# A change to a kernel

A Trainium2 kernel in raw Bass. Each change is traced through the code before it is run; then its result is given, and at the end why.

## The inputs

From the reference program:

~~~python
D_MODEL = 1024
BATCH = 1
SEQ = 1024
DEPTH = 1
DEC_BATCH = 8
DEC_SEQ = 4
PAST_LEN = 1024
PAGE_SIZE = 128
N_HEADS = 8
HEAD_DIM = 64
KV_HEADS = 4
ATT_WIDTH = N_HEADS * HEAD_DIM
IDX_HEADS = 8
IDX_DIM = 64
TOPK_MAX = 256
Q_BLOCK = 128
HG_HEADS = 4
HG_KDIM = 128
HG_VDIM = 128
HG_KWIDTH = HG_HEADS * HG_KDIM
HG_VWIDTH = HG_HEADS * HG_VDIM
HG_CHUNK = 64
D_FF = 2816
ROPE_THETA = 10000.0
NORM_EPS = 1e-6
_SEGMENTS = (ATT_WIDTH, KV_HEADS * HEAD_DIM, KV_HEADS * HEAD_DIM,
             IDX_HEADS * IDX_DIM, IDX_DIM, IDX_HEADS,
             HG_KWIDTH, HG_KWIDTH, HG_VWIDTH, HG_VWIDTH,
             D_MODEL, D_MODEL)
IN_COLS = sum(_SEGMENTS)
kernel_name = 'hybrid_dsa_hgrn2_macaron_step'
F32 = jnp.float32
~~~

The reference program's inputs, by name, type and shape:

~~~text
x_prompt: float32 [1, 1024, 1024]
x_sample: float32 [8, 4, 1024]
cache_k: float32 [1, 80, 128, 4, 64]
cache_v: float32 [1, 80, 128, 4, 64]
cache_idx_k: float32 [1, 80, 128, 64]
state_hgrn: float32 [1, 8, 4, 128, 128]
page_table: int32 [8, 8]
hg_lower_bound: float32 [2, 512]
ffn1_norm: float32 [1, 1024]
ffn1_w_gate: float32 [1, 1024, 2816]
ffn1_w_up: float32 [1, 1024, 2816]
ffn1_w_down: float32 [1, 2816, 1024]
mix_norm: float32 [1, 1024]
w_in: float32 [1, 1024, 5704]
q_norm: float32 [1, 64]
k_norm: float32 [1, 64]
hg_norm: float32 [1, 128]
w_branch_attn: float32 [1, 512, 1024]
w_branch_hgrn: float32 [1, 512, 1024]
w_out: float32 [1, 1024, 1024]
ffn2_norm: float32 [1, 1024]
ffn2_w_gate: float32 [1, 1024, 2816]
ffn2_w_up: float32 [1, 1024, 2816]
ffn2_w_down: float32 [1, 2816, 1024]
~~~

## The kernel

This version passes the check below. Parts that the changes do not touch are left out, as marked.

~~~python
import math
from contextlib import ExitStack
import numpy as np
import concourse.bass as bass
from concourse import mybir
from concourse.bass import DynSlice
F32 = mybir.dt.float32
F32R = mybir.dt.float32r
I32 = mybir.dt.int32
ACT = mybir.ActivationFunctionType
ALU = mybir.AluOpType
AX = mybir.AxisListType
P = 128
D = 1024
KD = D // P
SEQ = 1024
TILES = SEQ // P
TT = TILES + 1
DB, DT = 8, 4
NS = DB * DT
T = SEQ + NS
CH = 352
NCH = T // CH
TP = 1152
CHW = 384
CHUNK = [(0, 384), (384, 384), (768, 288)]
FF = 2816
NFF = FF // P
PAIRS = NFF // 2
EPS = 1e-6
UNIT = 1024
class Scope:
    retired = []
    def __init__(self, nc, tag):
        self.nc, self.tag, self.stack, self.sems, self.cleared = nc, tag, ExitStack(), [], []
        self.blocks = ExitStack()
    def __enter__(self):
        self.stack.__enter__()
        return self
    def __exit__(self, *a):
        self.blocks.close()
        for sem in self.cleared:
            self.nc.release_semaphore(sem)
            Scope.retired.remove(sem)
        Scope.retired.extend(self.sems)
        return self.stack.__exit__(*a)
    def sb(self, name, shape, dt=F32, side=None, align=32):
        return self.stack.enter_context(self.nc.sbuf_tensor(f"{self.tag}_{name}", shape, dt, side=side, align_bytes=align))
    def ps(self, name, shape, dt=F32):
        return self.stack.enter_context(self.nc.psum_tensor(f"{self.tag}_{name}", shape, dt))
    def sem(self, name):
        self.sems.append(self.nc.alloc_semaphore(name=f"{self.tag}_{name}"))
        return self.sems[-1]
    def block(self):
        return self.blocks.enter_context(self.nc.Block())
    def clear_retired(self, pool):
        for sem in Scope.retired:
            pool.sem_clear(sem)
        self.cleared = list(Scope.retired)
# ... lines 60 to 63 left out
def idle_products(nc, out, ident, count):
    for _ in range(count):
        nc.tensor.matmul(out, ident[:, :], ident[:, :], start=True, stop=True)
RAW = 3
# ... lines 68 to 70 left out
class EndRoom:
    def __init__(self, scope):
        self.square_sums = scope.sb("square_sums", [P, T])
        self.root = self.square_sums[:, 0:CHW]
        self.branches = scope.sb("branches", [P, 16 * T], F32R, align=512)
        self.gain = scope.sb("end_gain", [P, KD])
        weights = self.branches[:, 0:12 * UNIT].rearrange("p (a b) -> p a b", b=UNIT)
        self.whi, self.wlo = weights[:, 0:6, :], weights[:, 6:12, :]
        a = self.branches[:, 12 * UNIT:12 * UNIT + 4 * TP].rearrange("p (a b) -> p a b", b=TP)
        self.ahi, self.alo = a[:, 0:2, :], a[:, 2:4, :]
        self.loaded, self.gain_in = scope.sem("end_loaded"), scope.sem("end_gain_in")
        self.w_hi_done, self.w_lo_done = scope.sem("end_hi_done"), scope.sem("end_lo_done")
# ... lines 83 to 95 stand in the diff
            whi = s.sb("whi", [P, 6, UNIT], F32R)
            wlo = s.sb("wlo", [P, 6, UNIT], F32R)
            ahi = s.sb("ahi", [P, 2, TP], F32R)
            alo = s.sb("alo", [P, 2, TP], F32R)
            g = s.sb("gain", [P, KD])
        act_out = s.sb("silu", [P, 2, CHW])
        prod = s.sb("prod", [P, CHW])
        room = s.sb("room", [P, (KD + 1 if given else 12) * CHW])
        small = s.sb("small", [P, 4, TT])
        gu = s.ps("gu", [P, 2, 2, 512])
        dn = s.ps("dn", [P, 4, 512])
        if x_in is not None:
            rows = [room[:, n * D:(n + 1) * D] for n in range(3)]
            gain_rows = room[:, 3 * D:4 * D]
            junk = room[:, 4 * D:4 * D + D // 2].bitcast(mybir.dt.bfloat16)
            sq = room[:, 0:2 * CHW].rearrange("p (a b) -> p a b", a=2)
            full = room[:, 2 * CHW:10 * CHW].rearrange("p (a b) -> p a b", a=KD)
            root = room[:, 11 * CHW:12 * CHW]
        else:
# ... lines 115 to 121 stand in the diff
        logged, rooted, step, scaled = s.sem("logged"), s.sem("rooted"), s.sem("step"), s.sem("scaled")
        h_hi_done, h_lo_done = s.sem("h_hi_done"), s.sem("h_lo_done")
        raw_loaded = [s.sem(f"raw_loaded{n}") for n in range(RAW)]
        if given:
            w_hi_done, w_lo_done = given.w_hi_done, given.w_lo_done
        else:
            w_hi_done, w_lo_done = s.sem("w_hi_done"), s.sem("w_lo_done")
        gu_done, silu_done, prod_done = s.sem("gu_done"), s.sem("silu_done"), s.sem("prod_done")
# ... lines 130 to 149 left out
        def width(n):
            return P if n < TILES else NS
# ... lines 152 to 162 left out
        def _(sp):
            def load(i, u, wait=True):
                if wait:
                    sp.wait_ge(w_lo_done, 6 * i + u - RAW + 1)
                if u < 4:
                    src = gate_or_up(w_gate, w_up, i, u)
                    dst = raw[:, u % RAW, :].rearrange("p (k f) -> p k f", k=KD)
                else:
                    src = wd[DynSlice(2 * i + u - 4, 1)].rearrange("a p n -> (a p) n")
                    dst = raw[:, u % RAW, :]
                sp.dma_start(dst, src).then_inc(raw_loaded[u % RAW], 16)
            if x_in is not None:
                xp = x_in[0][0].rearrange("(n p) d -> n p d", p=P)
                xs = x_in[1].rearrange("b t d -> (b t) d")
                def load_row(n):
                    if n >= 3:
                        sp.wait_ge(y_turned, 2 * n - 4)
                    sp.dma_start(rows[n % 3][0:width(n), :], xp[n] if n < TILES else xs).then_inc(row_loaded[n % 3], 16)
                load_row(0)
                sp.dma_start(ident[:, :], constants).then_inc(ident_in, 16)
# ... lines 183 to 190 left out
                load(0, 3)
                for n in range(5, TT):
                    load_row(n)
                if next_gain is not None:
                    sp.dma_start(g[:, :], next_gain).then_inc(gain_in, 16)
                load(0, 4)
                load(0, 5)
            else:
                for u in range(4, 6):
                    load(0, u)
# ... lines 201 to 206 stand in the diff
                    sp.dma_start(x_out[:, :, cols(c)], xT[:, :, cols(c)]).then_inc(x_stored, 16)
                sp.wait_ge(x_stored, 16 * NCH)
            if y_out is not None:
                yp = y_out[0][0].rearrange("(n p) d -> n p d", p=P)
                ys = y_out[1].rearrange("b t d -> (b t) d")
                for n in range(TT):
                    sp.wait_ge(low_kept, n + 1)
                    sp.wait_ge(high_kept, n + 1)
                    sp.dma_start(yp[n] if n < TILES else ys, rows_out[n % 2][0:width(n), :]).then_inc(row_stored[n % 2], 16)
                for n in range(2):
                    sp.wait_ge(row_stored[n], 16 * ((TT + 1 - n) // 2))
        @block.gpsimd
        def _(pool):
            s.clear_retired(pool)
            def lo(i, u):
                pool.wait_ge(w_hi_done, 6 * i + u + 1)
                nc.gpsimd.tensor_tensor(wlo[:, u, :], raw[:, u % RAW, :], whi[:, u, :], ALU.subtract).then_inc(w_lo_done, 1)
            pool.wait_ge(w_lo_done, 4)
# ... lines 225 to 235 left out
            if next_gain is not None:
                pool.wait_ge(w_lo_done, 6 * PAIRS)
# ... lines 238 to 249 left out
        def _(act):
# ... lines 251 to 262 left out
            def keep_x_low(n):
                act.wait_ge(x_turned, 2 * n + 1)
                nc.scalar.activation(xT[:, 0:HALF, tokens(n)], dn[:, 0, :].rearrange("p (a b) -> p a b", b=P)[:, :, 0:width(n)],
                                     ACT.Copy).then_inc(x_low_kept, 1)
            def keep_y_hi(n):
                for h in range(2):
                    act.wait_ge(y_turned, 2 * n + h + 1)
                    nc.scalar.activation(hhi[:, h * HALF:(h + 1) * HALF, tokens(n)], dn[:, 2 + h, :].rearrange(
                        "p (a b) -> p a b", b=P)[:, :, 0:width(n)], ACT.Copy).then_inc(y_hi_kept, 1)
# ... lines 272 to 288 left out
            def h_hi(e, which=(0, 1)):
# ... lines 290 to 292 left out
                for h in which:
                    act.wait_ge(scaled, 2 * (e - E0) + h + 1)
                    k = slice(h * HALF, (h + 1) * HALF)
                    nc.scalar.activation(hhi[:, k, cols(c)], full[:, k, 0:size(c)], ACT.Copy).then_inc(h_hi_done, 1)
            def hi(i, u):
                if u < 4:
                    if not isinstance(i, int) or i:
                        act.wait_ge(gu_done, QS * i)
                elif not isinstance(i, int) or i:
                    act.wait_ge(down_done, OUTS_PER * i)
                act.wait_ge(raw_loaded[u % RAW], 32 * i + 16 * (u // RAW) + 16 - (16 * (2 if u % RAW == 0 else 1) if given else 0))
                nc.scalar.activation(whi[:, u, :], raw[:, u % RAW, :], ACT.Copy).then_inc(w_hi_done, 1)
# ... lines 305 to 393 left out
        def _(dve):
            steps = [0]
            def done(ins):
                ins.then_inc(step, 1)
                steps[0] += 1
                dve.wait_ge(step, steps[0])
# ... lines 400 to 583 left out
        def _(pe):
# ... lines 585 to 616 left out
            def sums(e):
                w = size(e % NCH)
                if e >= NCH:
# ... lines 620 to 622 left out
                    nc.tensor.matmul(dn[:, 3, 0:w], ones[:, :], total_sq[:, 0:w], start=True, stop=True).then_inc(summed, 1)
# ... lines 624 to 626 left out
            def gate_up(i, q, between=None):
                c, b = q // 2, q % 2
                if c == 0:
                    pe.wait_ge(w_lo_done, 6 * i + 2 * b + 2)
# ... lines 631 to 648 left out
            def down(i, j):
                c, k = j // KD, j % KD
                if j == 0:
                    pe.wait_ge(w_lo_done, 6 * i + 6)
# ... lines 653 to 714 left out
            if y_out is not None:
                n = 0
                for j in range(OUTS_PER):
                    down(LAST, j)
                    c = j // KD
                    if c and j % KD == 1 or j == OUTS_PER - 1:
                        while n < tiles_within(c - 1 if j < OUTS_PER - 1 else c):
                            turn_back(n)
                            n += 1
HD = 64
# ... lines 725 to 739 stand in the diff
    done(nc.vector.tensor_scalar(tmp, tmp, -0.5, 1.5, ALU.mult, ALU.add))
# ... lines 741 to 753 stand in the diff
        inv = s.sb("inv", [P, 4])
        root = s.sb("root", [P, 4])
        tmp = s.sb("tmp", [P, 4])
# ... lines 757 to 763 stand in the diff
        sn = s.sb("sn", [P, TT, HD])
        proj = s.ps("proj", [P, 4, 512])
# ... lines 766 to 772 stand in the diff
        turn_done, kept_done = s.sem("turn_done"), s.sem("kept_done")
        out_stored = [s.sem(f"out_stored{n}") for n in range(4)]
        stage_stored = [s.sem(f"stage_stored{n}") for n in range(2)]
# ... lines 776 to 789 stand in the diff
            return sum(1 for x in range(m) if f(x))
        def stored_before(m, slot):
            return sum(stores(x) for x in range(m) if x % 4 == slot)
        wv = w_in[0].rearrange("(k p) f -> p k f", p=P)
# ... lines 794 to 808 stand in the diff
                sp.dma_start(idx_pages[:, at, :], cache_idx_k[0][DynSlice(page, 1)].rearrange("a s d -> (a s) d")
                             ).then_inc(idx_pages_in, 16)
            for m in range(M):
                c, n = STEPS[m]
                if m == TT:
                    sp.wait_ge(table_in, 16)
                if TT <= m < TT + DB * PAGES // 2:
                    fetch(2 * (m - TT))
                    fetch(2 * (m - TT) + 1)
                if m in LOAD_AT:
                    load(LOAD_AT[m])
                rows = slice(0, P) if n < TILES else slice(SROW, P)
                at = slice(n * P, (n + 1) * P)
                o = out[rows, m % 4, :]
                if stores(m):
                    sp.wait_ge(out_done, m + 1)
                if kind(m) == "k":
                    dst = k_prompt[at] if n < TILES else k_sample
                    sp.dma_start(dst, o).then_inc(out_stored[m % 4], 16)
                elif kind(m) == "v":
                    dst = v_prompt[at] if n < TILES else v_sample
                    sp.dma_start(dst, o).then_inc(out_stored[m % 4], 16)
# ... lines 831 to 860 stand in the diff
                if m < 0 or m >= M or not turns(m):
                    return
                x = count(turns, m)
# ... lines 864 to 886 stand in the diff
                turn(m)
# ... lines 888 to 898 stand in the diff
                c, n = STEPS[m]
                act.wait_ge(turn_done, count(turns, m + 1))
# ... lines 901 to 922 stand in the diff
                    act.wait_ge(inv_done, count(normed, m + 1))
                    nc.scalar.activation(root[:, :], inv[:, :], ACT.Sqrt).then_inc(root_done, 1)
                keep(m - 4)
                if m in SPLIT_AT:
                    hi(SPLIT_AT[m])
            for m in range(M - 4, M):
                keep(m)
        @block.vector
        def _(dve):
            steps = [0]
            def done(ins):
                ins.then_inc(step, 1)
                steps[0] += 1
                dve.wait_ge(step, steps[0])
            def rope(src, n, heads):
                def over(table, a, b):
                    return table[:, n, a:b].unsqueeze(1).broadcast_to([P, heads, b - a])
                h = HD // 2
                a = ra[:, 0:heads * HD].rearrange("p (h d) -> p h d", d=HD)
                b = rb[:, 0:heads * HD].rearrange("p (h d) -> p h d", d=HD)
                done(nc.vector.tensor_tensor(a, src, over(cs, 0, HD), ALU.mult))
# ... lines 944 to 949 stand in the diff
                slot = m % 4
                x = taken[:, slot, :].rearrange("p (h d) -> p h d", d=HD)
                if normed(m):
                    dve.wait_ge(sq_done, count(normed, m + 1))
                    done(nc.vector.tensor_reduce(var[:, :], sq[:, m % 2, :].rearrange("p (h d) -> p h d", d=HD),
                                                 AX.X, ALU.add))
                    done(nc.vector.tensor_scalar(var[:, :], var[:, :], 1.0 / HD, EPS, ALU.mult, ALU.add))
                    nc.vector.reciprocal(inv[:, :], var[:, :]).then_inc(inv_done, 1)
                    dve.wait_ge(root_done, count(normed, m + 1))
                    newton_rsqrt(nc, done, root[:, :], var[:, :], tmp[:, :])
# ... lines 960 to 964 left out
                if m:
                    dve.wait_ge(out_done, m)
                if m >= 4:
                    dve.wait_ge(take_done, m + 1)
                    if turns(m - 4):
                        dve.wait_ge(turn_done, count(turns, m - 3))
                    if stores(m - 4):
                        dve.wait_ge(out_stored[slot], 16 * stored_before(m, slot))
                else:
# ... lines 974 to 986 stand in the diff
                    if kind(m) == "q":
                        o = out[:, slot, :].rearrange("p (r g d) -> p g r d", g=2, d=HD)
                        a = a.rearrange("p (g r) d -> p g r d", g=2)
                        b = b.rearrange("p (g r) d -> p g r d", g=2)
                    else:
                        o = out[:, slot, :].rearrange("p (h d) -> p h d", d=HD)
                    nc.vector.tensor_tensor(o, a, b, ALU.add).then_inc(out_done, 1)
SLABS = TILES - 2 + 1
# ... lines 995 to 998 left out
SW = PAST + DT
PADB = P + DT
# ... lines 1001 to 1008 left out
class FirstWeights:
    def __init__(self, scope):
        self.raw = scope.sb("sel_raw", [P, 2, UNIT], side="right", align=512)
        self.whi = scope.sb("sel_whi", [P, 2, UNIT], F32R, side="right", align=512)
        self.wlo = scope.sb("sel_wlo", [P, 2, UNIT], F32R, side="right", align=512)
        self.loaded = [scope.sem(f"sel_loaded{n}") for n in range(2)]
        self.hi_done, self.lo_done = scope.sem("sel_hi_done"), scope.sem("sel_lo_done")
    def load(self, engine, w_in, col, u):
        engine.dma_start(self.raw[:, u, :].rearrange("p (k f) -> p k f", k=KD),
                         w_in[0].rearrange("(k p) f -> p k f", p=P)[:, :, DynSlice(col, P)]).then_inc(self.loaded[u], 16)
def index_scores(nc, scores, qiT_d, kiT_d, wi_d, pages, pages_in, same_token, new_floor, ident, first, weights):
    with Scope(nc, "idx") as s:
# ... lines 1021 to 1033 left out
        k_raw, wide = relu_room[:, 0:T], relu_room[:, T:T + DB * PADB]
# ... lines 1035 to 1038 left out
        turned = s.ps("turned", [P, 2, 512])
# ... lines 1040 to 1044 left out
        loads = [s.sem("q_new_in"), s.sem("kiT_in"), s.sem("w_in"), s.sem("w_rows_in"), s.sem("sel_in"), s.sem("floor_in")]
        q_new_in, kiT_in, w_in, w_rows_in, sel_in, floor_in = loads
# ... lines 1047 to 1054 left out
        def split_lo(pool, t):
# ... lines 1056 to 1059 left out
            nc.gpsimd.tensor_tensor(q, q_raw[HD:P, :, :], q, ALU.subtract).then_inc(q_lo_done, 1)
            pool.wait_ge(q_lo_done, t - 1)
        @block.sync
        def _(sp):
            sp.dma_start(q_new[:, :, :], qiT_d[:, :, SEQ:T].rearrange("b p t -> p b t")).then_inc(q_new_in, 16)
            sp.dma_start(k_raw, kiT_d[0]).then_inc(kiT_in, 16)
            sp.dma_start(w[:, :, :], wi_d[0:SEQ].rearrange("(n p) h -> p n h", p=P)).then_inc(w_in, 16)
            for h in range(4):
                sp.dma_start(w_rows[NS * h:NS * (h + 1), :], wi_d[SEQ:T, 2 * h:2 * h + 2]).then_inc(w_rows_in, 16)
# ... lines 1069 to 1081 left out
        def _(pool):
            s.clear_retired(pool)
            pool.wait_ge(k_hi_done, 1)
            nc.gpsimd.tensor_tensor(k_lo[:, :], k_raw, k_hi[:, :], ALU.subtract).then_inc(k_lo_done, 1)
            for u in range(2):
                pool.wait_ge(first.hi_done, u + 1)
# ... lines 1088 to 1242 left out
SECTIONS = [("silu", 1608, 2, 0), ("silu", 3144, 2, 4), ("forget", 2120, 2, 8), ("gate", 3656, 8, 16)]
FEATS = 32
def select_keys_and_project(nc, scores, masks, hhi, hlo, w_in, feat_d, table, pages, pages_in, cache_k, first):
    with Scope(nc, "sel") as s:
        raw, whi, wlo = first.raw, first.whi, first.wlo
        stage = s.sb("stage", [P, 2, 2, T])
        over = s.sb("over", [P, SW], mybir.dt.bfloat16)
        equal = s.sb("equal", [P, SW], mybir.dt.bfloat16)
        rank = s.sb("rank", [P, SW])
        count = s.sb("count", [P, SLABS])
# ... lines 1253 to 1258 left out
        proj = s.ps("proj", [P, 2, NCH, 512])
        w_loaded, w_hi_done, w_lo_done = first.loaded, first.hi_done, first.lo_done
        bits_set = s.sem("bits_set")
        proj_done, proj_read, kept_done = s.sem("proj_done"), s.sem("proj_read"), s.sem("kept_done")
        stage_stored = [s.sem(f"stage_stored{n}") for n in range(2)]
        step, passes = s.sem("step"), s.sem("passes")
# ... lines 1265 to 1280 left out
        def _(sp):
            def body(n, i, pair, at_first):
                kind, col, _, at = SECTIONS[n]
# ... lines 1284 to 1321 left out
        def _(act):
            def hi(u, pair):
                act.wait_ge(w_loaded[u], 16 * pair + 16)
                nc.scalar.activation(whi[:, u, :], raw[:, u, :], ACT.Copy).then_inc(w_hi_done, 1)
            def body(n, i, pair, at_first, last=False):
                kind, _, _, at = SECTIONS[n]
# ... lines 1328 to 1352 left out
        def _(dve):
# ... lines 1354 to 1363 left out
            def done(ins, at=None):
                ins.then_inc(step, 1)
                steps[0] += 1
                dve.wait_ge(step, steps[0] if at is None else at)
# ... lines 1368 to 1394 left out
def attention(nc, mixed_d, masks, pages, first_pages_in, table, qT_d, kT_d, v_prompt, v_sample, cache_k, cache_v, causal, own,
# ... lines 1396 to 1399 left out
    with Scope(nc, "att") as s:
# ... lines 1401 to 1412 left out
        wide = s.sb("wide", [P, DB * PADB])
# ... lines 1414 to 1429 left out
        turned = s.ps("turned", [P, 2, 512])
# ... lines 1431 to 1453 left out
        def room(a):
# ... lines 1455 to 1475 left out
        def _(pool):
# ... lines 1477 to 1486 left out
            for G in range(2):
                pool.wait_ge(loaded[f"k{G}"], 32)
                hi, lo = k_hi[:, 2 * G:2 * G + 2, :], k_lo[:, 2 * G:2 * G + 2, :]
# ... lines 1490 to 1740 left out
        def _(dve):
# ... lines 1742 to 1793 left out
            for a in range(len(steps) + 5):
                if a >= 11 and (a - 3) % HEADS == 0:
# ... lines 1796 to 1804 left out
                    for G in range(2):
                        src = out_ps[:, G * half:(G + 1) * half].rearrange("p (g r d) -> p g r d", g=2, r=2)
# ... lines 1807 to 1823 left out
def recurrence(nc, mixed_d, feat_d, hv_d, state_in, state_prompt, state_sample, bound, hg_gain, resets, level_masks,
               ident, ones, xT, x_d, x_in, w_raw, load_first):
    RING = 4
    HALF_AT = (0, 4 * HD)
    with Scope(nc, "hg") as s:
# ... lines 1829 to 1841 left out
        hv = s.sb("hv", [P, TT, P])
# ... lines 1843 to 1866 left out
        turned = s.ps("turned", [P, 512])
# ... lines 1868 to 2194 left out
        def _(dve):
# ... lines 2196 to 2267 left out
            def mask(h, n):
                w = P if n < TILES else NS
                for i, x in halves_of(n):
# ... lines 2271 to 2278 left out
                    to, product = attn[0:w, n % 2 if n < TILES else 2, HALF_AT[x]:], pairs[0:w, i % RING, :]
# ... lines 2280 to 2283 left out
                    else:
                        lo, hi = (products_of(n, x)[y][1] for y in (0, 2))
# ... lines 2286 to 2529 left out
def merge(nc, xT, x_in, mixed_d, feat_d, w_attn, w_hgrn, w_out, raw, w_loaded, ident, ones, end, w_gate, w_up, end_gain):
    RING = 3
    with Scope(nc, "merge") as s:
# ... lines 2533 to 2537 left out
        whi = s.sb("whi", [P, 2, UNIT], F32R)
        wlo = s.sb("wlo", [P, 2, UNIT], F32R)
# ... lines 2540 to 2543 left out
        SQUARES = 2 * RING
# ... lines 2545 to 2549 left out
        ps = s.ps("ps", [P, 2, 2, 512])
# ... lines 2551 to 2554 left out
        w_hi_done, w_lo_done = s.sem("w_hi_done"), s.sem("w_lo_done")
# ... lines 2556 to 2558 left out
        out_done, out_added = s.sem("out_done"), s.sem("out_added")
# ... lines 2560 to 2639 left out
        def _(act):
            def hi(u):
                nc.scalar.activation(whi[:, u, :], raw[:, u, :], ACT.Copy).then_inc(w_hi_done, 1)
            def square(m):
                for c in range(NCH):
# ... lines 2645 to 2648 left out
                    dst = squares[:, n % SQUARES, :] if m else square_sums[:, c * CH:(c + 1) * CH]
# ... lines 2650 to 2690 left out
        def _(dve):
# ... lines 2692 to 2694 left out
            def gate(i, u, c, first):
# ... lines 2696 to 2706 left out
                hi = mhi[:, DynSlice(2 * i + u, 1), c * CH:(c + 1) * CH].rearrange("p a t -> p (a t)")
# ... lines 2708 to 2774 left out
            nc.vector.tensor_scalar(var, ps[:, 0, 0, 0:CHW], 1.0 / D, EPS, ALU.mult, ALU.add).then_inc(var_ready, 1)
# ... lines 2776 to 2787 left out
        def _(pe):
            def body(kind, i, pair, first):
                for u in range(2):
                    pe.wait_ge(w_lo_done, 2 * pair + u + 1)
                    for c in range(NCH):
# ... lines 2793 to 2805 left out
                        else:
# ... lines 2807 to 2814 left out
                            last.then_inc(out_done, 1)
# ... lines 2816 to 2822 left out
            for n in range(6):
# ... lines 2824 to 2828 left out
                pe.wait_ge(w_lo_done, 14 + u + 1)
# ... lines 2830 to 2834 left out
                last.then_inc(out_done, 1)
# ... lines 2836 to 2838 left out
def build(nc, a, o):
    scratch = {name: nc.dram_tensor(f"scratch_{name}", shape, F32).ap()
# ... lines 2841 to 2843 left out
    rows = {n: o[n].rearrange("a b t h d -> (a b t) (h d)") for n in ("k_prompt", "v_prompt", "k_sample", "v_sample")}
    rows |= {n: o[n].rearrange("a b t d -> (a b t) d") for n in ("idx_k_prompt", "idx_k_sample")}
    cache_k, cache_v = (a[n][0].rearrange("n s h d -> n s (h d)") for n in ("cache_k", "cache_v"))
    Scope.retired = []
    with Scope(nc, "core") as s:
        ident = s.sb("ident", [P, P])
        ones = s.sb("ones", [P, P])
        table = s.sb("table", [1, DB * PAGES], I32)
        w_loaded, x_in = [s.sem(f"w_loaded{u}") for u in range(2)], s.sem("x_in")
        values_in = [s.sem(f"values_in{n}") for n in range(SLOTS)]
        idx_pages_in, first_pages_in = s.sem("idx_pages_in"), s.sem("first_pages_in")
# ... lines 2855 to 2865 stand in the diff
                    token_projections(nc, hhi, hlo, a["w_in"], a["q_norm"], a["k_norm"], a["t_cos"], a["t_sin"], ident,
# ... lines 2867 to 2873 stand in the diff
                                 a["t_same_token"], a["t_new_floor"], ident, first, a["w_in"])
                mix = Scope(nc, "mix").__enter__()
                masks = mix.sb("masks", [P, SLABS, SW], mybir.dt.bfloat16)
                pages = mix.sb("pages", [P, SLOTS * PAGES, KV * HD])
                select_keys_and_project(nc, scores, masks, hhi, hlo, a["w_in"], scratch["feat"], table, pages, first_pages_in,
                                        cache_k, first)
        attention(nc, scratch["mixed"], masks, pages, first_pages_in, table, scratch["qT"], scratch["kT"], rows["v_prompt"],
                  rows["v_sample"], cache_k, cache_v, a["t_causal"], a["t_own"], ident, values_in)
        mix.__exit__(None, None, None)
        with Scope(nc, "rear") as rear:
# ... lines 2884 to 2898 left out
            hhi = rear.sb("hhi", [P, KD, TP], F32R, side="right", align=512)
            hlo = rear.sb("hlo", [P, KD, TP], F32R, side="right", align=512)
            feed_forward(nc, "ff2", xT, hhi, hlo, a["ffn2_norm"], a["ffn2_w_gate"], a["ffn2_w_up"], a["ffn2_w_down"], ident,
                         ones, y_out=(o["y_prompt"], o["y_sample"]), given=end)
    with nc.Block() as block:
        @block.gpsimd
        def _(pool):
            for sem in Scope.retired:
# ... lines 2907 to 2955 left out
~~~

## The check

Each version is built for the chip and then run in the instruction-level simulator with its race detector on. The run must end, and the outputs must be finite and agree with the reference within bounds. A version can fail by a data race, a semaphore race, a deadlock, NaN or inf, wrong values, a read of memory that it has not written, or a refusal by the build. The simulator fills memory that was never written with NaN and refuses most reads of bytes that still belong to an earlier tile.

## Change 1, to the kernel above

~~~diff
--- before.py
+++ after.py
@@ -83,13 +83,13 @@
 def gate_or_up(w_gate, w_up, n, u):
     return (w_gate, w_up)[u % 2][0].rearrange("(k p) f -> p k f", p=P)[:, :, DynSlice((2 * n + u // 2) * P, P)]
 def feed_forward(nc, tag, xT, hhi, hlo, gain, w_gate, w_up, w_down, ident, ones, x_in=None, gain_row=None, next_gain=None,
-                 y_out=None, constants=None, x_out=None, given=None):
+                 y_out=None, constants=None, x_out=None, given=None, hand=None):
     HALF = KD // 2
     LAST = PAIRS - 1
     E0 = NCH if x_in is not None else 0
     S0 = NCH if x_in is not None else 1
     with Scope(nc, tag) as s:
-        raw = s.sb("raw", [P, RAW, UNIT])
+        raw = hand.room if hand else s.sb("raw", [P, RAW, UNIT])
         if given:
             whi, wlo, ahi, alo, g = given.whi, given.wlo, given.ahi, given.alo, given.gain
         else:
@@ -115,7 +115,7 @@
             full = room[:, 0:KD * CHW].rearrange("p (a b) -> p a b", a=KD)
             root = room[:, KD * CHW:(KD + 1) * CHW]
         rows_out = [room[:, n * D:(n + 1) * D] for n in range(2)]
-        total_sq = raw[:, 0, 0:CHW]
+        total_sq = raw[:, RAW - 1, 0:CHW]
         sumsq, row_var, row_root, row_tmp = (small[:, n, :] for n in range(4))
         gain_in = given.gain_in if given else s.sem("gain_in")
         squared, summed, var_ready, gathered = s.sem("squared"), s.sem("summed"), s.sem("var_ready"), s.sem("gathered")
@@ -201,6 +201,9 @@
             with sp.Fori(1, PAIRS) as i:
                 for u in range(6):
                     load(i, u)
+            if hand:
+                sp.wait_ge(w_lo_done, 6 * PAIRS - 1)
+                sp.dma_start(hand.first, hand.columns).then_inc(hand.first_in, 16)
             if x_out is not None:
                 for c in range(NCH):
                     sp.wait_ge(down_added, added_through(c))
@@ -725,15 +728,27 @@
 HEADS, KV = 8, 4
 CW = 256
 SROW = P - NS
-CHUNKS = [("ki", 1536, 0), ("q", 0, 0), ("v", 768, 0), ("q", 256, 2), ("hv", 2632, 0), ("k", 512, 0), ("hv", 2888, CW),
-          ("qi", 1024, 0), ("qi", 1280, 2)]
-GROUPS = [(3, 4), (5, 6), (7,), (8,)]
-STEPS = [(0, 0), (0, 1)] + [(c, n + 2 * (c == 0)) for n in range(TT) for c in (1, 2, 0) if n + 2 * (c == 0) < TT]
-STEPS += [(c, n) for group in GROUPS for n in range(TT) for c in group]
-LOAD_AT = {0: 2, 3: 3, 18: 4, 24: 5, 29: 6, 37: 7, 47: 8}
-SPLIT_AT = {0: 2, 13: 3, 23: 4, 31: 5, 36: 6, 49: 7, 54: 8}
+CHUNKS = [("v", 768, 0), ("q", 0, 0), ("hv", 2632, 0), ("q", 256, 2), ("hv", 2888, CW), ("k", 512, 0), ("qi", 1024, 0),
+          ("qk", 1280, 2)]
+LEAD = 3
+PLAIN = [(c, n) for c in (0, 2, 4) for n in range(TT)]
+NORMED = [(c, n) for c in (1, 3, 5) for n in range(TT)]
+STEPS = PLAIN[:LEAD] + [step for j in range(3 * TT - LEAD) for step in (NORMED[j], PLAIN[j + LEAD])]
+STEPS += [step for n in range(LEAD) for step in (NORMED[3 * TT - LEAD + n], (6, n))]
+STEPS += [(6, n) for n in range(LEAD, TT)] + [(7, n) for n in range(TT)]
+LOAD_AT = {1: 2, 5: 3, 12: 4, 16: 5, 25: 6, 40: 7}
+SPLIT_AT = {0: 1, 6: 2, 10: 3, 17: 4, 22: 5, 35: 6, 57: 7}
 WS = 4
 KI_COLS = HD + HEADS
+QK = CW + KI_COLS
+class Hand:
+    def __init__(self, scope, w_in):
+        self.room = scope.sb("hand", [P, RAW, UNIT], side="right")
+        self.first = self.room[:, 0:2, :].rearrange("p a b -> p (a b)").rearrange("p (k c) -> p k c", c=CW)
+        self.out = self.room[:, 2, :].rearrange("p (a b) -> p a b", b=CW)
+        at = CHUNKS[0][1]
+        self.columns = w_in[0].rearrange("(k p) f -> p k f", p=P)[:, :, at:at + CW]
+        self.first_in = scope.sem("first_in")
 def newton_rsqrt(nc, done, root, var, tmp):
     done(nc.vector.tensor_tensor(tmp, root, root, ALU.mult))
     done(nc.vector.tensor_tensor(tmp, tmp, var, ALU.mult))
@@ -741,13 +756,16 @@
     done(nc.vector.tensor_tensor(root, root, tmp, ALU.mult))
 def token_projections(nc, hhi, hlo, w_in, q_gain, k_gain, cos, sin, ident, qT_d, kT_d, qiT_d, kiT_d, wi_d, hv_d,
                       k_prompt, k_sample, v_prompt, v_sample, ki_prompt, ki_sample, table, page_table, idx_pages, idx_pages_in,
-                      cache_idx_k):
+                      cache_idx_k, hand):
     NC = len(CHUNKS)
     M = NC * TT
+    KEEP_LATER = 5
     with Scope(nc, "tok") as s:
-        raw = s.sb("raw", [P, 2, KD, CW])
+        raw = [hand.first, s.sb("raw", [P, KD, CW])[:, :, :]]
         whi = s.sb("whi", [P, WS, KD, CW], F32R)
         wlo = s.sb("wlo", [P, WS, KD, CW], F32R)
+        ki_in = s.sb("ki_in", [P, 4, KI_COLS])
+        ki_out = s.sb("ki_out", [P, 2, 2 * HD + HEADS])
         taken = s.sb("taken", [P, 4, CW])
         sq = s.sb("sq", [P, 2, CW])
         var = s.sb("var", [P, 4])
@@ -757,7 +775,7 @@
         xn = s.sb("xn", [P, CW])
         ra = s.sb("ra", [P, CW])
         rb = s.sb("rb", [P, CW])
-        out = s.sb("out", [P, 4, CW])
+        out = hand.out
         stage = s.sb("stage", [P, 2, 2, T])
         gains = s.sb("gains", [P, 2, HD])
         cs = s.sb("cs", [P, TT, HD])
@@ -766,7 +784,9 @@
         turned = s.ps("turned", [P, 2, 4, P])
         w_loaded = [s.sem(f"w_loaded{n}") for n in range(2)]
         tables_in, table_in = s.sem("tables_in"), s.sem("table_in")
+        first_hi, first_lo = s.sem("first_hi"), s.sem("first_lo")
         w_hi_done, w_lo_done = s.sem("w_hi_done"), s.sem("w_lo_done")
+        ki_stored = [s.sem(f"ki_stored{n}") for n in range(2)]
         proj_done, take_done, sq_done = s.sem("proj_done"), s.sem("take_done"), s.sem("sq_done")
         inv_done, root_done = s.sem("inv_done"), s.sem("root_done")
         step, out_done = s.sem("step"), s.sem("out_done")
@@ -776,14 +796,19 @@
         block = s.block()
         def kind(m):
             return CHUNKS[STEPS[m][0]][0]
-        def width(c):
-            return KI_COLS if CHUNKS[c][0] == "ki" else CW
         def normed(m):
-            return kind(m) in "qk"
+            return kind(m) in ("q", "k")
         def turns(m):
             return kind(m) not in ("v", "hv")
         def stores(m):
-            return {"k": 1, "v": 1, "hv": 1, "ki": 2}.get(kind(m), 0)
+            return int(kind(m) in ("k", "v", "hv"))
+        def weights(w, c):
+            if kind_of(c) == "qk":
+                wide = w[:, 0:2, :, :].rearrange("p s k c -> p (s k c)")[:, 0:KD * QK]
+                return wide.rearrange("p (k c) -> p k c", c=QK)
+            return w[:, c % WS, :, :]
+        def kind_of(c):
+            return CHUNKS[c][0]
         def stage_of(c):
             return sum(1 for x in CHUNKS[:c] if x[0] not in ("v", "hv"))
         def count(f, m):
@@ -794,15 +819,28 @@
         @block.sync
         def _(sp):
             def load(c):
-                if c >= 2:
+                if c == 2:
+                    sp.wait_ge(first_lo, 2)
+                elif c > 2:
+                    sp.wait_ge(w_lo_done, c - 2)
+                at = CHUNKS[c][1]
+                sp.dma_start(raw[c % 2], wv[:, :, at:at + CW]).then_inc(w_loaded[c % 2], 16)
+                if kind_of(c) == "qk":
                     sp.wait_ge(w_lo_done, c - 1)
-                w, at = width(c), CHUNKS[c][1]
-                sp.dma_start(raw[:, c % 2, :, 0:w], wv[:, :, at:at + w]).then_inc(w_loaded[c % 2], 16)
-            load(0)
+                    sp.dma_start(raw[(c + 1) % 2][:, :, 0:KI_COLS], wv[:, :, at + CW:at + QK]).then_inc(w_loaded[(c + 1) % 2], 16)
+            def store_stage(m):
+                c = STEPS[m][0]
+                sp.wait_ge(kept_done, count(turns, m + 1))
+                dst = {"q": qT_d, "k": kT_d, "qi": qiT_d, "qk": qiT_d}[kind(m)]
+                b, at = CHUNKS[c][2], stage_of(c) % 2
+                sp.dma_start(dst[b:b + 2].rearrange("b p t -> p b t"), stage[:, at, :, :]).then_inc(stage_stored[at], 16)
+                if kind(m) == "qk":
+                    sp.dma_start(kiT_d[0:1].rearrange("b p t -> p b t"), stage[:, 1 - at, 0:1, :]
+                                 ).then_inc(stage_stored[1 - at], 16)
+            load(1)
             for dst, src in ((gains[:, 0, :], q_gain.partition_broadcast(P)), (gains[:, 1, :], k_gain.partition_broadcast(P)),
                              (cs[:, :, :], cos), (sn[:, :, :], sin)):
                 sp.dma_start(dst, src).then_inc(tables_in, 16)
-            load(1)
             sp.dma_start(table[:, :], page_table.rearrange("(a b) n -> a (b n)", a=1)).then_inc(table_in, 16)
             def fetch(at):
                 page = sp.value_load(table[0:1, at:at + 1], min_val=0, max_val=N_POOL - 1)
@@ -831,30 +869,31 @@
                 elif kind(m) == "hv":
                     dst = hv_d[n * P:n * P + (P if n < TILES else NS), CHUNKS[c][2]:CHUNKS[c][2] + CW]
                     sp.dma_start(dst, o).then_inc(out_stored[m % 4], 16)
-                elif kind(m) == "ki":
+                elif kind(m) == "qk":
+                    sp.wait_ge(out_done, m + 1)
                     dst = ki_prompt[at] if n < TILES else ki_sample
-                    sp.dma_start(dst, o[:, 0:HD]).then_inc(out_stored[m % 4], 16)
+                    sp.dma_start(dst, ki_out[rows, n % 2, 0:HD]).then_inc(ki_stored[n % 2], 16)
                     dst = wi_d[n * P:n * P + (P if n < TILES else NS)]
-                    sp.dma_start(dst, o[:, 2 * HD:2 * HD + HEADS]).then_inc(out_stored[m % 4], 16)
-                if n == TT - 1 and turns(m):
-                    sp.wait_ge(kept_done, count(turns, m + 1))
-                    dst = {"q": qT_d, "k": kT_d, "qi": qiT_d, "ki": kiT_d}[kind(m)]
-                    b = CHUNKS[c][2]
-                    nb = 1 if kind(m) == "ki" else 2
-                    sp.dma_start(dst[b:b + nb].rearrange("b p t -> p b t"), stage[:, stage_of(c) % 2, 0:nb, :]
-                                 ).then_inc(stage_stored[stage_of(c) % 2], 16)
+                    sp.dma_start(dst, ki_out[rows, n % 2, 2 * HD:2 * HD + HEADS]).then_inc(ki_stored[n % 2], 16)
+                if m >= KEEP_LATER and STEPS[m - KEEP_LATER][1] == TT - 1 and turns(m - KEEP_LATER):
+                    store_stage(m - KEEP_LATER)
+            store_stage(M - 1)
             for slot in range(4):
                 sp.wait_ge(out_stored[slot], 16 * stored_before(M, slot))
             for slot in range(2):
-                sp.wait_ge(stage_stored[slot], 16 * ((stage_of(NC) + 1 - slot) // 2))
+                sp.wait_ge(ki_stored[slot], 32 * ((TT + 1 - slot) // 2))
+            for slot in range(2):
+                sp.wait_ge(stage_stored[slot], 16 * 3)
         @block.gpsimd
         def _(pool):
             s.clear_retired(pool)
-            for c in range(NC):
-                w = width(c)
-                pool.wait_ge(w_hi_done, c + 1)
-                nc.gpsimd.tensor_tensor(wlo[:, c % WS, :, 0:w], raw[:, c % 2, :, 0:w], whi[:, c % WS, :, 0:w],
-                                        ALU.subtract).then_inc(w_lo_done, 1)
+            for c in range(1, NC):
+                hi, lo = weights(whi, c), weights(wlo, c)
+                pool.wait_ge(w_hi_done, c)
+                last = nc.gpsimd.tensor_tensor(lo[:, :, 0:CW], raw[c % 2], hi[:, :, 0:CW], ALU.subtract)
+                if kind_of(c) == "qk":
+                    last = nc.gpsimd.tensor_tensor(lo[:, :, CW:QK], raw[(c + 1) % 2][:, :, 0:KI_COLS], hi[:, :, CW:QK], ALU.subtract)
+                last.then_inc(w_lo_done, 1)
         @block.tensor
         def _(pe):
             def turn(m):
@@ -864,23 +903,28 @@
                 if x >= 2:
                     pe.wait_ge(kept_done, x - 1)
                 pe.wait_ge(out_done, m + 1)
-                for b in range(1 if kind(m) == "ki" else 2):
+                for b in range(2):
                     last = nc.tensor.transpose(turned[:, x % 2, b, :], out[:, m % 4, b * P:(b + 1) * P], ident[:, :])
+                if kind(m) == "qk":
+                    last = nc.tensor.transpose(turned[:, x % 2, 2, :], ki_out[:, STEPS[m][1] % 2, 0:2 * HD], ident[:, :])
                 last.then_inc(turn_done, 1)
-            idle_products(nc, proj[:, 3, 0:P], ident, 12)
+            idle_products(nc, proj[:, 3, 0:P], ident, 6)
             for m in range(M):
                 c, n = STEPS[m]
-                w = width(c)
-                if n == 0:
-                    pe.wait_ge(w_lo_done, c + 1)
+                w = QK if kind(m) == "qk" else CW
+                hi, lo = weights(whi, c), weights(wlo, c)
+                if n == 0 and c:
+                    pe.wait_ge(w_lo_done, c)
                 if m >= 4:
                     pe.wait_ge(take_done, m - 3)
                 tok = slice(n * P, (n + 1) * P) if n < TILES else slice(T - P, T)
                 for k in range(KD):
                     ps = proj[:, m % 4, 0:w]
-                    nc.tensor.matmul(ps, hhi[:, k, tok], whi[:, c % WS, k, 0:w], start=(k == 0), stop=False)
-                    nc.tensor.matmul(ps, hhi[:, k, tok], wlo[:, c % WS, k, 0:w], start=False, stop=False)
-                    last = nc.tensor.matmul(ps, hlo[:, k, tok], whi[:, c % WS, k, 0:w], start=False, stop=(k == KD - 1))
+                    if m == 0 and k % (KD // 2) == 0:
+                        pe.wait_ge(first_lo, 1 + k // (KD // 2))
+                    nc.tensor.matmul(ps, hhi[:, k, tok], hi[:, k, :], start=(k == 0), stop=False)
+                    nc.tensor.matmul(ps, hhi[:, k, tok], lo[:, k, :], start=False, stop=False)
+                    last = nc.tensor.matmul(ps, hlo[:, k, tok], hi[:, k, :], start=False, stop=(k == KD - 1))
                 last.then_inc(proj_done, 1)
                 turn(m - 3)
             for m in range(M - 3, M):
@@ -888,11 +932,15 @@
         @block.scalar
         def _(act):
             def hi(c):
-                w = width(c)
-                act.wait_ge(w_loaded[c % 2], 16 * (c // 2) + 16)
-                if c >= WS:
+                to = weights(whi, c)
+                act.wait_ge(w_loaded[c % 2], 16 * ((c + 1) // 2))
+                if kind_of(c) == "qk":
+                    act.wait_ge(w_loaded[(c + 1) % 2], 16 * (c // 2 + 1))
+                    act.wait_ge(proj_done, max(STEPS.index((x, TT - 1)) for x in (c - 2, c - 3)) + 1)
+                    nc.scalar.activation(to[:, :, CW:QK], raw[(c + 1) % 2][:, :, 0:KI_COLS], ACT.Copy)
+                elif c >= WS:
                     act.wait_ge(proj_done, STEPS.index((c - WS, TT - 1)) + 1)
-                nc.scalar.activation(whi[:, c % WS, :, 0:w], raw[:, c % 2, :, 0:w], ACT.Copy).then_inc(w_hi_done, 1)
+                nc.scalar.activation(to[:, :, 0:CW], raw[c % 2], ACT.Copy).then_inc(w_hi_done, 1)
             def keep(m):
                 if m < 0 or m >= M or not turns(m):
                     return
@@ -901,22 +949,26 @@
                 at = stage_of(c)
                 if n == 0 and at >= 2:
                     act.wait_ge(stage_stored[at % 2], 16 * (at // 2))
-                nb = 1 if kind(m) == "ki" else 2
+                if n == 0 and kind(m) == "qk":
+                    act.wait_ge(stage_stored[1 - at % 2], 16 * 2)
                 x = count(turns, m) % 2
-                if n < TILES:
-                    dst, src = stage[:, at % 2, 0:nb, n * P:(n + 1) * P], turned[:, x, 0:nb, :]
-                else:
-                    dst, src = stage[:, at % 2, 0:nb, SEQ:T], turned[:, x, 0:nb, SROW:P]
-                nc.scalar.activation(dst, src, ACT.Copy).then_inc(kept_done, 1)
-            hi(0)
-            hi(1)
+                to, cols = (slice(n * P, (n + 1) * P), slice(0, P)) if n < TILES else (slice(SEQ, T), slice(SROW, P))
+                last = nc.scalar.activation(stage[:, at % 2, :, to], turned[:, x, 0:2, cols], ACT.Copy)
+                if kind(m) == "qk":
+                    last = nc.scalar.activation(stage[:, 1 - at % 2, 0, to], turned[:, x, 2, cols], ACT.Copy)
+                last.then_inc(kept_done, 1)
+            act.wait_ge(hand.first_in, 16)
+            for x in range(2):
+                k = slice(x * KD // 2, (x + 1) * KD // 2)
+                nc.scalar.activation(whi[:, 0, k, :], hand.first[:, k, :], ACT.Copy).then_inc(first_hi, 1)
             for m in range(M):
                 c, n = STEPS[m]
-                w = width(c)
                 act.wait_ge(proj_done, m + 1)
                 if m >= 4:
                     act.wait_ge(out_done, m - 3)
-                nc.scalar.activation(taken[:, m % 4, 0:w], proj[:, m % 4, 0:w], ACT.Copy).then_inc(take_done, 1)
+                if kind(m) == "qk":
+                    nc.scalar.activation(ki_in[:, m % 4, :], proj[:, m % 4, CW:QK], ACT.Copy)
+                nc.scalar.activation(taken[:, m % 4, :], proj[:, m % 4, 0:CW], ACT.Copy).then_inc(take_done, 1)
                 if normed(m):
                     act.wait_ge(take_done, m + 1)
                     nc.scalar.activation(sq[:, m % 2, :], taken[:, m % 4, :], ACT.Square).then_inc(sq_done, 1)
@@ -944,6 +996,10 @@
                 done(nc.vector.tensor_tensor(b[:, :, 0:h], src[:, :, h:HD], over(sn, 0, h), ALU.mult))
                 done(nc.vector.tensor_tensor(b[:, :, h:HD], src[:, :, 0:h], over(sn, h, HD), ALU.mult))
                 return a, b
+            for x in range(2):
+                k = slice(x * KD // 2, (x + 1) * KD // 2)
+                dve.wait_ge(first_hi, x + 1)
+                nc.vector.tensor_tensor(wlo[:, 0, k, :], hand.first[:, k, :], whi[:, 0, k, :], ALU.subtract).then_inc(first_lo, 1)
             dve.wait_ge(tables_in, 64)
             for m in range(M):
                 c, n = STEPS[m]
@@ -974,13 +1030,17 @@
                     dve.wait_ge(take_done, m + 1)
                 if not turns(m):
                     nc.vector.tensor_copy(out[:, slot, :], taken[:, slot, :]).then_inc(out_done, 1)
-                elif kind(m) == "ki":
-                    x = x[:, 0:1, :]
-                    a, b = rope(x, n, 1)
-                    o = out[:, slot, :].rearrange("p (h d) -> p h d", d=HD)
+                elif kind(m) == "qk":
+                    a, b = rope(x, n, 4)
+                    done(nc.vector.tensor_tensor(out[:, slot, :].rearrange("p (h d) -> p h d", d=HD), a, b, ALU.add))
+                    if n >= 2:
+                        dve.wait_ge(turn_done, count(turns, m - 1))
+                        dve.wait_ge(ki_stored[n % 2], 32 * (n // 2))
+                    a, b = rope(ki_in[:, slot, 0:HD].rearrange("p (h d) -> p h d", d=HD), n, 1)
+                    o = ki_out[:, n % 2, 0:2 * HD].rearrange("p (h d) -> p h d", d=HD)
                     done(nc.vector.tensor_tensor(o[:, 0:1, :], a, b, ALU.add))
                     done(nc.vector.tensor_copy(o[:, 1:2, :], o[:, 0:1, :]))
-                    nc.vector.tensor_scalar(out[:, slot, 2 * HD:2 * HD + HEADS], taken[:, slot, HD:HD + HEADS],
+                    nc.vector.tensor_scalar(ki_out[:, n % 2, 2 * HD:2 * HD + HEADS], ki_in[:, slot, HD:KI_COLS],
                                             float(HEADS) ** -0.5, None, ALU.mult).then_inc(out_done, 1)
                 else:
                     a, b = rope(x, n, 4)
@@ -2855,11 +2915,13 @@
         with Scope(nc, "front") as front:
             hhi = front.sb("hhi", [P, KD, TP], F32R, side="right", align=512)
             hlo = front.sb("hlo", [P, KD, TP], F32R, side="right", align=512)
+            hand_over = Scope(nc, "over").__enter__()
+            hand = Hand(hand_over, a["w_in"])
             with Scope(nc, "x1") as x1:
                 xT = x1.sb("xT", [P, KD, T], align=512)
                 feed_forward(nc, "ff1", xT, hhi, hlo, None, a["ffn1_w_gate"], a["ffn1_w_up"], a["ffn1_w_down"], ident, ones,
                              x_in=(a["x_prompt"], a["x_sample"]), gain_row=a["ffn1_norm"][0], next_gain=a["mix_norm"],
-                             constants=a["t_ident"], x_out=scratch["x"])
+                             constants=a["t_ident"], x_out=scratch["x"], hand=hand)
             with Scope(nc, "proj") as proj:
                 with Scope(nc, "fetch") as fetch:
                     idx_pages = fetch.sb("idx_pages", [P, DB * PAGES, HD])
@@ -2867,7 +2929,8 @@
                                       scratch["qT"], scratch["kT"], scratch["qiT"], scratch["kiT"], scratch["wi"],
                                       scratch["hv"], rows["k_prompt"], rows["k_sample"], rows["v_prompt"], rows["v_sample"],
                                       rows["idx_k_prompt"], rows["idx_k_sample"], table, a["page_table"], idx_pages,
-                                      idx_pages_in, a["cache_idx_k"])
+                                      idx_pages_in, a["cache_idx_k"], hand)
+                    hand_over.__exit__(None, None, None)
                     scores = proj.sb("scores", [P, SLABS, SW], side="right")
                     first = FirstWeights(proj)
                     index_scores(nc, scores, scratch["qiT"], scratch["kiT"], scratch["wi"], idx_pages, idx_pages_in,
~~~

### Trace

1. The hunks in order.
   - `feed_forward`: `raw` becomes `hand.room`; `total_sq` moves from raw slot 0 to slot 2.
   - Its sync queue adds a DMA into `hand.first` (slots 0 and 1) that increments `first_in`.
   - `CHUNKS`, `STEPS`, `LOAD_AT` and `SPLIT_AT` are rewritten: eight chunks, with ki joined to the last qi as "qk", width `QK` = 256 + 72 = 328. `Hand` is new.
   - `token_projections`: `raw` becomes a list, `out` becomes `hand.out`; `ki_in`, `ki_out`, `first_hi`, `first_lo` and `ki_stored` are new; `weights()` lets qk span weight slots 0 and 1.
   - Sync: new `load` and `store_stage`; stage stores are delayed by `KEEP_LATER = 5`.
   - Pool, PE, ACT and DVE follow: chunk 0 is split by ACT and DVE, and qk has a third transpose.
   - `build`: scope "over" holds `Hand` and closes before `scores`.

2. Steps by number. `PLAIN[:3]` gives m = 0..2. The 24 pairs give 3..50, the three pairs with chunk 6 give 51..56, (6,3)..(6,8) are 57..62, and (7,0)..(7,8) are 63..71. That is 72 = 8 × 9 = `M`. Chunk spans: c0 0–14, c1 3–19, c2 16–32, c3 21–37, c4 34–50, c5 39–55, c6 52–62, c7 63–71.

3. Does the early load into `hand.first` overwrite live weights? It waits for `w_lo_done` at 6·11 − 1 = 65, so units 0..4 of the last pair are finished. Unit 3 used slot 0, unit 4 slot 1, and unit 5 uses slot 2. Each low part follows its high part (`pool.wait_ge(w_hi_done, 6 * i + u + 1)`), so both readers are done. `total_sq` is now in slot 2, outside the destination. Its writer is in left-out lines; the printed `pool.wait_ge(w_lo_done, 6 * PAIRS)` is the count that frees slot 2. ACT waits for `first_in` at 16 before reading. Nothing adverse is printed here.

4. Space in the token scope, in bytes: ident, ones and table 1280; hhi and hlo 73728; hand 12288; idx_pages 16384; raw 8192; whi and wlo 65536; ki_in 1152; ki_out 1088; taken 4096; sq 2048; four small tiles 128; xn, ra and rb 3072; stage 16896; gains 512; cs and sn 4608. Total 211008. The Trainium skill's SBUF page gives about 208 KiB usable, so at most about 1,800 bytes remain.

5. Weight loads. `load(2)` waits for `first_lo` 2, after both readers of `hand.first`. `load(3)`..`load(7)` wait for `w_lo_done` 1..5, and the ki part waits for 6. Final counts: `w_loaded[1]` is 64 from chunks 1, 3, 5, 7; `w_loaded[0]` is 64 from 2, 4, 6 plus ki. `hi(7)` asks for 16·4 and 16·(3 + 1), both 64. Its target is 8·328 = 2624 columns, slot 0 and 576 of slot 1, last read by c4 and c5; it waits for `proj_done` 56, and c5 ends at 55. Closed.

6. Operands. A 328-column product fits a 512-column bank. The third transpose lies at column 256 of the same 512-column bank of `turned`. Pool touches only SBUF. `ki_in` is written on ACT just ahead of `taken`, whose increment comes second; the Trainium skill calls ACT's queue strict FIFO. `ki_out` columns 0..135 are written before the step's `out_done`, which sync and PE wait for.

7. Stage slots. `stage_of` gives c1 0, c3 1, c5 2, c6 3, c7 4. So c1 and c5 use slot 0, c3 and c6 use slot 1, and c7 puts qi in slot 0 and ki in slot 1. At c7's first keep, `act.wait_ge(stage_stored[1 - at % 2], 16 * 2)` is `stage_stored[1] >= 32`. Its increments before then can only be c3's store (16) and c6's store (16), so c6's store must already have finished. The count is right; when does sync issue that store?

8. c6 ends at step 62. Sync issues `store_stage(m - KEEP_LATER)` when m = 67. In the same iteration, earlier in the text, the qk branch runs `sp.wait_ge(out_done, m + 1)`, that is 68. The store of c6 therefore waits until DVE completes step 67, which is (7,4).

9. What does DVE need for step 67? `n` is 4, so it runs `dve.wait_ge(turn_done, count(turns, m - 1))` with m − 1 = 66: the turn of step 65 must be complete. That wait protects `ki_out[:, 0]`, last used by step 65. The only increment of `out_done` in a qk step is on the closing `tensor_scalar`, after this wait, so `out_done` cannot reach 68 earlier.

10. What does `turn(65)` need? Steps 57..71 all turn, so for step 65, `x` is `count(turns, 65)` and `pe.wait_ge(kept_done, x - 1)` asks that the turn two places back, step 63, has been kept. PE issues this in its m = 68 iteration, whose products need only `take_done` 65; nothing supplies the kept count otherwise.

11. What does `keep(63)` need? ACT calls `keep(m - 4)` at m = 67, after the take of step 67. Step 63 is (7,0), so `n == 0` and both stage waits apply. `stage_stored[0] >= 32` is met by c1 and by c5, stored at sync m = 60. `stage_stored[1] >= 32` needs c6's store of step 8.

12. Is there a way out of the ring? DVE step 67 waits for `turn(65)`; `turn(65)` for `keep(63)`; `keep(63)` for c6's store; that store for `out_done` 68, which is DVE step 67. An off-by-one would break it, so the neighbours are run. Step 65 (n = 2) needs `turn(63)`, which needs `keep(61)`, free at ACT m = 65. Step 66 (n = 3) needs `turn(64)`, which needs `keep(62)`: c6 with n = 8, no stage wait, done at ACT m = 66. `ki_stored[0] >= 64` at step 67 is fed by steps 63 and 65. So everything through step 66 proceeds, and step 67 is the first that closes the ring. `stage_stored[1]` has no other source: the ki store comes only from the final `store_stage(M - 1)`. The ring does not depend on timing.

13. Earlier stage stores for contrast. c1 (step 19) is stored at sync m = 24 after `out_done` 25; c3 (37) at 42 after `out_done` 43; c5 (55) at 60 with no `out_done` wait in that iteration. The first keep that reuses a slot before c7 is c5's step 39, needing c1's store. None of these depends back on a later keep.

14. Ranking. The ring at step 67 is certain on every schedule. The tight space total fits by the sum in step 4. The forecast is a hang: sync at `out_done` 68, DVE at the turn of step 65, PE at the keep of step 63 and ACT at `stage_stored[1]` 32 wait for each other, with no output fault expected before that point.

Verdict before the run: it deadlocks (chance of passing: 3 in 100).

### Result

The version deadlocked.

~~~text
DeadlockException: Deadlock detected!
simulate(): machine quiescent with 7 timeline(s) still parked — deadlock:
  Core 0: DVE waits for PE, PE waits for ACT, ACT waits for SP, SP waits for DVE.
  The program has branches, so an instruction said to be still to come may never run.
  Core 0: DVE is stuck at I-7542 (EventSemaphore, just before kernel.py:995): tok_turn_done (Sem167) is 38 and must be >= 39. PE I-5883 (Matmult, kernel.py:909) would add 1, but comes 3 instructions after I-5880, where PE is stuck; 6 more instructions would add to it.
  Core 0: PE is stuck at I-5880 (EventSemaphore, just before kernel.py:907): tok_kept_done (Sem168) is 36 and must be >= 37. ACT I-6405 (Activation, kernel.py:958) would add 1, but comes 1 instruction after I-6404, where ACT is stuck; 8 more instructions would add to it.
  Core 0: ACT is stuck at I-6404 (Activation, kernel.py:956): tok_stage_stored1 (Sem174) is 16 and must be >= 32. SP I-3908 (DMACopy, kernel.py:836) would add 16, but comes 2 instructions after I-3905, where SP is stuck; 1 more instruction would add to it.
  Core 0: SP is stuck at I-3905 (DMACopy, kernel.py:875): tok_out_done (Sem166) is 67 and must be >= 68. DVE I-7553 (TensorScalarPtr, kernel.py:1043) would add 1, but comes 6 instructions after I-7542, where DVE is stuck; 4 more instructions would add to it.
  ... the rest is left out
~~~

## Trying a fix

Steps 8 to 12 found this: DVE at `tok_turn_done` 39, PE at `tok_kept_done` 37, ACT at `tok_stage_stored1` 32, SP at `tok_out_done` 68. `KEEP_LATER = 5` set it off. Chunk 6's store must precede that SP wait; 4 places it in iteration 66.

~~~diff
--- before.py
+++ after.py
@@ -760,5 +760,5 @@
     NC = len(CHUNKS)
     M = NC * TT
-    KEEP_LATER = 5
+    KEEP_LATER = 4
     with Scope(nc, "tok") as s:
         raw = [hand.first, s.sb("raw", [P, KD, CW])[:, :, :]]
~~~

Iteration 66 waits only for `out_done` 67, which needs the keep of step 62, not of 63; the store then frees ACT. The stores of c1, c3 and c5 move to 23, 41 and 59, where the keeps need only earlier sync work. Final counts stay 48 per stage slot and no space is added. Iterations 68 to 71 wait on no further stage store. The remaining risk is a hidden fault in the last qk steps or a later scope. Chance of passing: 87 in 100.

The patched version passed the check.

The pass confirms that the ring at step 67 is gone and that no hidden fault shows in the simulator; the patched version was not run on a chip. It cures the fault and gives up one step of the stores' delay. Moving the store above iteration 67's `out_done` wait with 5 kept would also break the ring (not run). "waits only for `out_done` 67" is false: the store also runs `sp.wait_ge(kept_done, count(turns, m + 1))`, for 36.

## Why change 1 failed

The rule comes from code and message: a queue stops at its first unmet wait, so nothing behind that wait can be what meets it. Before the change, each stage store was issued in the iteration of its chunk's last tile, and no `ki_out` shared between steps made DVE wait for a turn two steps back. A chip would hang too: the Trainium skill's page on debugging hangs lists unsatisfiable semaphore waits as a cause.

The trace in hindsight. The forecast was right. Steps 8 to 12 decided it, and the message confirms each link. Step 12's claim that steps 65 and 66 get through is settled by the message: `out_done` is 67. Step 3 rested partly on left-out lines for the writer of `total_sq`. Step 4's total, 211008, recounts and the build accepted it; the patched version, which leaves the buffers and weight loads of steps 3 to 6 alone, passed in the simulator, which settles nothing for the chip. The trace named no second fault.

To carry over. When a store that frees a staging slot is postponed on an in-order queue, list the waits that now precede it there and follow each through the other engines, to see whether one needs the slot that the store frees; run the steps around the slot's reuse with real counts.
